# A change to a kernel

A Trainium2 kernel in raw Bass. Each change is traced through the code before it is run; then its result is given, and at the end why.

## The inputs

From the reference program:

~~~python
D_MODEL = 2048
BATCH = 1
SEQ = 256
DEPTH = 2
DEC_BATCH = 1
DEC_SEQ = 32
PAST_LEN = 128
CHUNK = 64
SUB = 16
N_MIXERS = 2
N_HG_LAYERS = (DEPTH + 1) // 2
N_MLA_LAYERS = DEPTH // 2
HG_EXPAND = 128
HG_HEADS = D_MODEL // HG_EXPAND
HG_DK = HG_EXPAND
HG_DV = D_MODEL // HG_HEADS
HG_DIM = HG_HEADS * HG_DK
MLA_HEADS = 16
Q_LORA = 512
KV_LORA = 512
NOPE_DIM = 128
ROPE_DIM = 64
V_DIM = 128
ROPE_BASE = 10000.0
Q_BLOCK = 128
D_FF = 5632
CONV_K = 3
EPS = 1e-6
kernel_name = 'hybrid_hgrn2_mla_convffn_stream_step'
F32 = jnp.float32
_drawn_inputs = setup_inputs
def setup_inputs(seed: int = 0) -> dict:
    key = jax.random.key(seed)
    ks = jax.random.split(key, 24)
    nrm = lambda k, shape, scale: jax.random.normal(k, shape, F32) * scale
    gain = lambda k, shape: 1.0 + 0.05 * jax.random.normal(k, shape, F32)
    return {
        'x_prompt': nrm(ks[0], (BATCH, SEQ, D_MODEL), 1.0),
        'x_sample': nrm(ks[1], (DEC_BATCH, DEC_SEQ, D_MODEL), 1.0),
        'state_hgrn': nrm(ks[2], (N_HG_LAYERS, DEC_BATCH, HG_HEADS, HG_DK, HG_DV), 0.5),
        'cache_ckv': nrm(ks[3], (N_MLA_LAYERS, DEC_BATCH, PAST_LEN, KV_LORA), 1.0),
        'cache_kpe': nrm(ks[4], (N_MLA_LAYERS, DEC_BATCH, PAST_LEN, ROPE_DIM), 1.0),
        'state_conv': nrm(ks[5], (DEPTH, DEC_BATCH, CONV_K - 1, 2 * D_FF), 1.0),
        'norm_w': gain(ks[6], (DEPTH, 4, D_MODEL)),
        'lb_logits': nrm(ks[7], (DEPTH + 1, HG_DIM), 0.1),
        'hgrn_w_in': nrm(ks[8], (N_HG_LAYERS, D_MODEL, 4 * HG_DIM), D_MODEL ** -0.5),
        'hgrn_gnorm_w': gain(ks[9], (N_HG_LAYERS, HG_DV)),
        'hgrn_w_out': nrm(ks[10], (N_HG_LAYERS, HG_HEADS * HG_DV, D_MODEL), (HG_HEADS * HG_DV) ** -0.5),
        'mla_w_down': nrm(ks[11], (N_MLA_LAYERS, D_MODEL, Q_LORA + KV_LORA + ROPE_DIM), D_MODEL ** -0.5),
        'mla_q_norm_w': gain(ks[12], (N_MLA_LAYERS, Q_LORA)),
        'mla_kv_norm_w': gain(ks[13], (N_MLA_LAYERS, KV_LORA)),
        'mla_w_uq': nrm(ks[14], (N_MLA_LAYERS, Q_LORA, MLA_HEADS * (NOPE_DIM + ROPE_DIM)), Q_LORA ** -0.5),
        'mla_w_ukv': nrm(ks[15], (N_MLA_LAYERS, KV_LORA, MLA_HEADS * (NOPE_DIM + V_DIM)), KV_LORA ** -0.5),
        'mla_w_out': nrm(ks[16], (N_MLA_LAYERS, MLA_HEADS * V_DIM, D_MODEL), (MLA_HEADS * V_DIM) ** -0.5),
        'ffn_w_in': nrm(ks[17], (DEPTH, D_MODEL, 2 * D_FF), D_MODEL ** -0.5),
        'ffn_conv_w': nrm(ks[18], (DEPTH, CONV_K, 2 * D_FF), CONV_K ** -0.5),
        'ffn_conv_b': nrm(ks[19], (DEPTH, 2 * D_FF), 0.02),
        'ffn_w_out': nrm(ks[20], (DEPTH, D_FF, D_MODEL), D_FF ** -0.5),
    }
def setup_inputs(seed=0):
    import zlib
    import numpy as np
    out = dict(_drawn_inputs(seed))
    spreads = {}
    factors = {}
    for name, (base, spread) in spreads.items():
        noise = np.random.default_rng([zlib.crc32(name.encode()), seed]).standard_normal(out[name].shape)
        drawn = base * np.exp(spread * noise) if base else spread * noise
        out[name] = __import__('jax').numpy.asarray(drawn.astype(out[name].dtype))
    for name, factor in factors.items():
        out[name] = (out[name] * factor).astype(out[name].dtype)
    return out
~~~

## The kernel

This version passes the check below. Parts that the changes do not touch are left out, as marked.

~~~python
import math
from contextlib import ExitStack
import concourse.bass as bass
from concourse import mybir
F32 = mybir.dt.float32
F32R = mybir.dt.float32r
U32 = mybir.dt.uint32
ALU = mybir.AluOpType
ACT = mybir.ActivationFunctionType
AX_X = mybir.AxisListType.X
P = 128
TP = 256
TS = 32
T = TP + TS
PAST = 128
TK = TP + PAST + TS
EPS = 1e-6
LEVELS = 7
RING = 4
UNITS = 8
LATENT = 4
EXP_LN_SET = 6
# ... lines 23 to 27 left out
def trunk_program(nc, a):
    D = a["x"].shape[1] * P
    KT = D // P
    HEADS = KT
    FT = 2 * (a["w_fo"].shape[2] // P)
    HF = FT // 2
    PAIRS = HEADS // 2
    SCALE = float(P + 64) ** -0.5
# ... lines 36 to 39 left out
    order = [("hgrn_in", HEADS, gemm4, 4), ("hgrn_out", KT // 4, gemm4, 4)]
    for layer in range(2):
# ... lines 42 to 45 left out
        for half in range(2):
            order += [(f"ffn_in{layer}{half}", HF // 2, gemm4, 4), (f"ffn_out{layer}{half}", KT // 4, out4, 4)]
    chunk0, tile0, c, t = {}, {}, 0, 0
    for name, trips, chunks, tiles in order:
# ... lines 50 to 59 left out
    TILES = {name: tiles for name, _, _, tiles in order}
    def chunks_of(phase, i):
        return FIRST[phase] if phase in FIRST and isinstance(i, int) and i == 0 else CHUNKS[phase]
    class Chunk:
        def __init__(self, phase, i, k):
            n = len(CHUNKS[phase])
            at = chunk0[phase] + k
            self.first = isinstance(i, int) and at + i * n < RING
            self.slot = (at + (i * n if isinstance(i, int) else 0)) % RING
            assert isinstance(i, int) or n % RING == 0
            self.number = i * n + at
            if isinstance(i, int):
                self.load = (at + i * n) // RING
            else:
                self.load = i * (n // RING) + at // RING
            self.tile, self.start, self.units = chunks_of(phase, i)[k]
    def tile_number(phase, i, t):
        return i * TILES[phase] + (tile0[phase] + t)
    with ExitStack() as ctx:
        def sb(name, shape, dt=F32):
            return ctx.enter_context(nc.sbuf_tensor(name, shape, dt))
        def sem(name):
            return ctx.enter_context(nc.semaphore(name))
        psum = [ctx.enter_context(nc.psum_tensor(f"bank{n}", [P, 512], F32)) for n in range(5)]
        scores3 = ctx.enter_context(nc.psum_tensor("bank5", [P, 3, 512], F32))
        psum += [scores3[:, n, :] for n in range(3)]
        raw = sb("raw", [P, RING, UNITS * P])
        w_hi = sb("w_hi", [P, RING, UNITS * P], F32R)
        w_lo = sb("w_lo", [P, RING, UNITS * P], F32R)
        X = sb("X", [P, KT, T])
# ... lines 90 to 92 left out
        with ExitStack() as mixer:
            def sbm(name, shape, dt=F32):
                taken["mixer"] += 4 * math.prod(shape[1:])
                return mixer.enter_context(nc.sbuf_tensor(name, shape, dt))
# ... lines 97 to 105 left out
        with ExitStack() as ffn:
            def sbf(name, shape, dt=F32):
                taken["ffn"] += 4 * math.prod(shape[1:])
                return ffn.enter_context(nc.sbuf_tensor(name, shape, dt))
# ... lines 110 to 115 left out
        Y = sb("Y", [P, max(KT, 16), T])
        yt = sb("yt", [P, 4, T])
        ssq = sb("ssq", [P, T])
        ssx = sb("ssx", [P, T])
        ones = sb("ones", [P, P])
# ... lines 121 to 129 left out
        norm_w = sb("norm_w", [P, 2, 4, KT])
# ... lines 131 to 140 left out
        LR, RSA, RSB = small[:, 0, :], small[:, 1, :], small[:, 2, :]
        H_HI = h_hi[:, 0:KT * T].rearrange("p (k t) -> p k t", t=T)
# ... lines 143 to 147 left out
        hi_done, lo_done, chunk_done = sem("hi_done"), sem("lo_done"), sem("chunk_done")
        evacuated = sem("evacuated")
        filled = sem("filled")
        n_sum, n_log, n_rstd = sem("n_sum"), sem("n_log"), sem("n_rstd")
        y_scaled, x_ready = sem("y_scaled"), sem("x_ready")
        x_squared, x_summed = sem("x_squared"), sem("x_summed")
        n_hi, h_ready = sem("n_hi"), sem("h_ready")
# ... lines 155 to 157 left out
        EARLY = [{}, {10: 4, 13: 5}, {10: 4, 13: 5}, {10: 4, 13: 5}]
# ... lines 159 to 167 left out
        def split_hi(act, phase, i, k):
            ch = Chunk(phase, i, k)
            act.wait_ge(loaded[ch.slot], 16 * (ch.load + 1))
            if not ch.first:
                act.wait_ge(chunk_done, ch.number - (RING - 1))
            n = ch.units * P
            act.activation(w_hi[:, ch.slot, 0:n], raw[:, ch.slot, 0:n], ACT.Copy).then_inc(hi_done, 1)
        def split_lo(dve, phase, i, k):
            ch = Chunk(phase, i, k)
            dve.wait_ge(hi_done, ch.number + 1)
            n = ch.units * P
            dve.tensor_tensor(w_lo[:, ch.slot, 0:n], raw[:, ch.slot, 0:n], w_hi[:, ch.slot, 0:n].bitcast(F32),
                              ALU.subtract).then_inc(lo_done, 1)
# ... lines 181 to 195 left out
        def split_next(eng, split, phase, ks):
            if phase in NEXT:
                for k in ks:
                    split(eng, NEXT[phase], 0, k)
        def gemm_chunk(pe, phase, i, k, hi, lo, kt, ready=None):
# ... lines 201 to 204 left out
            bank = psum[(ch.tile + (i * TILES[phase] if isinstance(i, int) else 0)) % 4]
# ... lines 206 to 211 left out
        def last_chunk(phase, i, t):
            return Chunk(phase, i, tile_chunks(phase, i, t)[-1]).number + 1
# ... lines 214 to 274 left out
        on = yt[:, 0, :]
# ... lines 276 to 312 left out
        def hgrn_act(act, j, gemm, main, tail):
# ... lines 314 to 331 left out
            if main:
# ... lines 333 to 335 left out
                act.activation(HG.EX[:, 2 * T:3 * T], graw[:], ACT.Exp, scale=-1.0).then_inc(S["exps"], 1)
# ... lines 337 to 339 left out
                act.activation(HG.SG, HG.SG, ACT.Exp, scale=-1.0).then_inc(S["sigmoids"], 1)
# ... lines 341 to 345 left out
            if tail:
                act.wait_ge(S["o_raw"], t + 1)
                act.activation(o_sq, OV[:, 0:T], ACT.Square).then_inc(S["o_squared"], 1)
# ... lines 349 to 354 left out
            if main:
                act.wait_ge(S["v_turned"], r + 1)
                act.activation(vtok[0:BL, :, :], TR[0:BL, 0:3 * P], ACT.Copy).then_inc(S["v_tok"], 1)
# ... lines 358 to 366 left out
            if main:
# ... lines 368 to 372 left out
                act.activation(halves(key_a, 1)[1], halves(key, 1)[1], ACT.Copy).then_inc(S["odd_ready"], 1)
            if tail:
                act.wait_ge(S["o_summed"], t + 1)
                act.activation(LR, GS[:, 0:T], ACT.Ln, scale=1.0 / P, bias=eps[:, 0:1]).then_inc(S["o_logs"], 1)
                act.wait_ge(S["o_logs"], t + 1)
                act.activation(RSA, LR, ACT.Exp, scale=-0.5).then_inc(S["o_rstd"], 1)
            if gemm:
                act.wait_ge(chunk_done, last_chunk(IN, j, 0))
                if main:
                    act.wait_ge(S["gates"], r + 1)
                act.activation(HG.EX[:, 0:T], psum[0][:, 0:T], ACT.Copy).then_inc(evacuated, 1)
                act.wait_ge(chunk_done, last_chunk(IN, j, 1))
                act.activation(qraw[:], psum[1][:, 0:T], ACT.Copy).then_inc(evacuated, 1)
            if tail:
                act.wait_ge(S["o_ready"], t + 1)
                act.activation(o_hi[:, bass.ds(t, 1), :], on.unsqueeze(1), ACT.Copy).then_inc(S["o_hi"], 1)
        def hgrn_dve(dve, j, gemm, main, tail):
# ... lines 390 to 392 left out
            if tail:
# ... lines 394 to 399 left out
                dve.drain()
                dve.copy_predicated(even, ie.unsqueeze(1).to_broadcast([BL, NB, BL // 2]), scores3[0:BL, :, EVEN:EVEN + 48])
                dve.drain()
                z = dve.copy_predicated(odd, pair_mask[0:BL, :].bitcast(U32).unsqueeze(1).to_broadcast([BL, NB, BL // 2]),
                                        scores3[0:BL, :, A0:A0 + 48])
                for m, groups, c0, lv in ((FINE, FINE_G, A0 + 48, 1), (COARSE, COARSE_G, B0, 3)):
                    for g, at, n in (groups[1], groups[0], groups[2]):
# ... lines 407 to 409 left out
                        dve.drain()
# ... lines 411 to 416 left out
            if main:
# ... lines 418 to 420 left out
                dve.tensor_scalar(fgate[:], HG.SG[:, 0:T], oml[:, bass.ds(r, 1)], lb[:, bass.ds(r, 1)],
                                  ALU.mult, ALU.add).then_inc(S["fgates"], 1)
# ... lines 423 to 428 left out
            if tail:
# ... lines 430 to 438 left out
                dve.scalar_tensor_tensor(out=s_mid[:, 1, :], in0=s_mid[:, 0, :], scalar=HG.EB[:, 2 * BL - 1:2 * BL],
                                         in1=SU[:, P:2 * P], op0=ALU.mult, op1=ALU.add).then_inc(S["second_state"], 1)
                dve.wait_ge(S["second_state"], t + 1)
                dve.scalar_tensor_tensor(out=s_new[:, 0, :], in0=s_mid[:, 1, :], scalar=HG.EB[:, TP - 1:TP],
                                         in1=SU[:, 2 * P:3 * P], op0=ALU.mult, op1=ALU.add).then_inc(S["states"], 1)
            if main:
                dve.wait_ge(S["logf"], r + 1)
                dve.tensor_tensor_scan(HG.B, carry[:], fgate[:], 0.0, ALU.mult, ALU.add).then_inc(S["decays"], 1)
# ... lines 447 to 493 left out
            if tail:
                dve.wait_ge(S["o_hi"], t + 1)
                dve.tensor_tensor(o_lo[:, bass.ds(t, 1), :], on.unsqueeze(1), o_hi[:, bass.ds(t, 1), :].bitcast(F32),
                                  ALU.subtract).then_inc(S["o_done"], 1)
        def hgrn_pe(pe, j, gemm, main, tail):
# ... lines 499 to 538 left out
            if tail:
                pe.wait_ge(S["o_squared"], t + 1)
                pe.matmul(GS[:, 0:T], ones[:], o_sq, start=True, stop=True).then_inc(S["o_summed"], 1)
# ... lines 542 to 564 left out
            if isinstance(j, int) and j == HEADS + 1:
                late(9)
        def hgrn_pool(pool, j):
            for t, x in enumerate((HG.EX[:, 0:T], qraw, vfm, graw)):
                pool.wait_ge(evacuated, tile_number(IN, j, t) + 1)
                pool.tensor_tensor(x, x, RSB, ALU.mult).then_inc(S["scaled"], 1)
        def state_load(eng, t):
            eng.dma_start(s_old[:], a["s_in"][bass.ds(t, 1), :, :].rearrange("h k v -> k (h v)")).then_inc(S["s_loaded"], 16)
        def run_hgrn(eng, step, first):
            first(eng)
            step(eng, 1, True, True, False)
            step(eng, 2, True, True, True)
            with eng.Fori(3, HEADS) as j:
# ... lines 578 to 625 stand in the diff
                    for k in to_split(phase, i, t):
                        split(eng, phase, i, k)
                    if t > 0 or before:
                        drain(eng, phase, i if t else i - 1, t - 1 if t else n - 1)
            trip(0, False)
            if trips > 2:
                with eng.Fori(1, trips) as i:
                    trip(i, True)
# ... lines 634 to 650 stand in the diff
                at_first = ready if ready and Chunk(phase, 0, k).tile == 0 else None
                gemm_chunk(pe, phase, 0, k, hi, lo, kt, at_first)
            if TRIPS[phase] > 1:
                with pe.Fori(1, TRIPS[phase]) as i:
                    for k in range(len(CHUNKS[phase])):
                        gemm_chunk(pe, phase, i, k, hi, lo, kt)
        stages = [(None, (0, 0)), ((0, 1), (0, 2)), ((0, 3), (1, 0)), ((1, 1), (1, 2)), ((1, 3), None)]
        stat = {}
        n = 0
        for s, (post, pre) in enumerate(stages):
            stat[s, "post"] = n
            n += post is not None
            stat[s, "pre"] = n
            n += pre is not None
        SQ = [sq[:], LR]
        def rstd(act, n, bank, out, width):
            act.wait_ge(n_sum, n + 1)
            act.activation(out, bank[:, 0:T], ACT.Ln, scale=1.0 / width, bias=eps[:, 0:1]).then_inc(n_log, 1)
            act.wait_ge(n_log, n + 1)
            act.activation(out, out, ACT.Exp, scale=-0.5).then_inc(n_rstd, 1)
        def load_set(act, number):
            act.add_instruction(mybir.InstLoadActFuncSet(act_func_set_id=number, name=nc.get_next_instruction_name(),
# ... lines 673 to 692 stand in the diff
            load_set(act, EXP_LN_SET)
            split_hi(act, IN, 0, 0)
            split_hi(act, IN, 0, 1)
            act.wait_ge(norm_w_in, 16)
            for k in range(KT):
                if k == KT // 2:
                    split_hi(act, IN, 0, 2)
                    split_hi(act, IN, 0, 3)
                act.wait_ge(x_in[k // 4], 16)
                act.activation(H_HI[:, k, :], X[:, k, :], ACT.Copy, scale=norm_w[:, lb_, wb, k:k + 1]).then_inc(n_hi, 1)
            for k in range(KT):
                if k % 4 == 2:
                    split_hi(act, IN, 0, 4 + k // 4)
                act.activation(Y[:, k, :], X[:, k, :], ACT.Square).then_inc(x_squared, 1)
        def start_dve(dve):
            lb_, wb = stages[0][1]
            split_lo(dve, IN, 0, 0)
            split_lo(dve, IN, 0, 1)
            dve.wait_ge(norm_w_in, 16)
            for k in range(KT):
                if k == KT // 2:
                    split_lo(dve, IN, 0, 2)
                    split_lo(dve, IN, 0, 3)
                dve.wait_ge(n_hi, k + 1)
# ... lines 717 to 747 stand in the diff
                half = KT >> (n + 1)
                if n:
                    dve.wait_ge(x_summed, SUMS * s + n)
                out = ssx[:].unsqueeze(1) if half == 1 else Y[:, 0:half, :]
                dve.tensor_tensor(out, Y[:, 0:half, :], Y[:, half:2 * half, :], ALU.add).then_inc(x_summed, 1)
        rows_done, conv_step, conv_done = sem("f_rows"), sem("f_conv_step"), sem("f_conv")
        f_scaled = sem("f_scaled")
        silu_done, prod_done, g_hi_done, g_done = sem("f_silu"), sem("f_prod"), sem("f_g_hi"), sem("f_g")
        conv_stored = sem("conv_stored")
        NI = HF // 2
        def ffn_base(layer, half):
            return 2 * layer + half
        def f_tile(layer, half, i, t):
            return i * 4 + (ffn_base(layer, half) * NI * 4 + t)
        def f_hid(layer, half, i, jj):
            return i * 2 + (ffn_base(layer, half) * NI * 2 + jj)
        def f_col(half, i, t):
            return i * 4 + (half * NI * 4 + t)
# ... lines 766 to 773 stand in the diff
                        split_hi(act, phase, i, k)
                else:
# ... lines 776 to 785 stand in the diff
                act.activation(cv[:, 2 * jj, :], cv[:, 2 * jj, :], ACT.Silu).then_inc(silu_done, 1)
            def g_top(i, jj):
                act.wait_ge(prod_done, f_hid(layer, half, i, jj) + 1)
                act.activation(g_hi[:, bass.ds(i * 2 + jj, 1), :], prod[:, jj:jj + 1, :], ACT.Copy).then_inc(g_hi_done, 1)
            hi(0)
            if stats:
                for n in range(2):
                    split_hi(act, phase, 1, n)
                    evac(0, n)
                pre_stat_act(act, {0: 1, 2: 3}[ffn_base(layer, half)])
                load_set(act, SILU_SET)
                split_hi(act, phase, 1, 2)
# ... lines 798 to 813 left out
        def ffn_dve(dve, layer, half, i, gemm, prev):
# ... lines 815 to 826 left out
            def conv(i, t):
# ... lines 828 to 834 left out
                dve.tensor_scalar(cv[:, t, :], ext[:, t, 2:EXT], tap(2), tap(3), ALU.mult, ALU.add).then_inc(conv_step, 1)
                dve.wait_ge(conv_step, n * 2 + 1)
                dve.scalar_tensor_tensor(out=cv[:, t, :], in0=ext[:, t, 1:EXT - 1], scalar=tap(1), in1=cv[:, t, :],
                                         op0=ALU.mult, op1=ALU.add).then_inc(conv_step, 1)
                dve.wait_ge(conv_step, n * 2 + 2)
                dve.scalar_tensor_tensor(out=cv[:, t, :], in0=ext[:, t, 0:EXT - 2], scalar=tap(0), in1=cv[:, t, :],
                                         op0=ALU.mult, op1=ALU.add).then_inc(conv_done, 1)
            def gated(i, jj):
                dve.wait_ge(silu_done, f_hid(layer, half, i, jj) + 1)
                dve.wait_ge(conv_done, f_tile(layer, half, i, 2 * jj + 1) + 5)
# ... lines 845 to 847 left out
            def g_rest(i, jj):
                dve.wait_ge(g_hi_done, f_hid(layer, half, i, jj) + 1)
                at = bass.ds(i * 2 + jj, 1)
                dve.tensor_tensor(g_lo[:, at, :], prod[:, jj:jj + 1, :], g_hi[:, at, :].bitcast(F32),
                                  ALU.subtract).then_inc(g_done, 1)
# ... lines 853 to 869 left out
        def ffn_pool(pool, layer, half, i):
            phase = f"ffn_in{layer}{half}"
            for t in range(4):
                pool.wait_ge(evacuated, tile_number(phase, i, t) + 1)
                pool.wait_ge(conv_done, f_tile(layer, half, i, t) + 1)
                pool.tensor_tensor(ext[:, t, 2:2 + TP], yt[:, t, 0:TP], RSB[:, 0:TP], ALU.mult)
                pool.tensor_tensor(ext[:, t, 4 + TP:EXT], yt[:, t, TP:T], RSB[:, TP:T], ALU.mult).then_inc(f_scaled, 1)
                at = bass.ds(f_col(half, i, t), 1)
                pool.tensor_copy(ext[:, t:t + 1, 2 + TP:4 + TP], conv_old[:, layer, at, :])
                pool.wait_ge(f_scaled, f_tile(layer, half, i, t) + 5)
                new = ext[:, t, EXT - 2 * (TS + 2):EXT].rearrange("p (s c) -> p s c", c=TS + 2)[:, :, TS:TS + 2]
                pool.tensor_copy(conv_new[:, at, :].rearrange("p a (s c) -> p (a s) c", c=2), new).then_inc(rows_done, 1)
# ... lines 882 to 895 left out
        m = {n: sem("m_" + n) for n in [
# ... lines 897 to 917 left out
        SC = [psum[5], psum[7]]
        SS = [psum[6], psum[4]]
        LAST = slice(P - TS, P)
        SPANS = [(0, P), (P, TP)]
        PAIR = "pairs"
        KV, CQ = slice(LATENT, 2 * LATENT), slice(0, LATENT)
        def latent_rstd(act, n, bank, out):
            act.wait_ge(m["lat_stat"], n + 1)
            act.activation(out, bank[:, 0:T], ACT.Ln, scale=1.0 / (LATENT * P), bias=eps[:, 0:1]).then_inc(m["lat_log"], 1)
            act.wait_ge(m["lat_log"], n + 1)
            act.activation(out, out, ACT.Exp, scale=-0.5).then_inc(m["lat_rstd"], 1)
        def down_splits(eng, split, ks):
            for k in ks:
                split(eng, "down", 0, k)
        def down_act(act):
            down_splits(act, split_hi, to_split("down", 0, 0))
# ... lines 934 to 942 stand in the diff
            act.wait_ge(chunk_done, Chunk("down", 0, 13).number + 1)
            act.wait_ge(m["cache_in"], 16 * (LATENT + 2))
            act.activation(CK_HI[:, :, TP:TP + PAST], cache, ACT.Copy)
            act.wait_ge(m["kv_scaled"], LATENT)
            act.activation(CK_HI[:, :, 0:TP], Y[:, KV, 0:TP], ACT.Copy)
# ... lines 948 to 954 stand in the diff
                act.activation(CQ_HI[:, k, :], Y[:, k, :], ACT.Copy).then_inc(m["q_hi"], 1)
        def latent_scale(dve, n, ks, scaled):
            dve.wait_ge(m["lat_rstd"], n + 1)
# ... lines 958 to 971 stand in the diff
                dve.tensor_tensor(ssq[:], y, y, ALU.mult).then_inc(m["summed"], 1)
                return
            dve.tensor_tensor(sq[:], y, y, ALU.mult).then_inc(m["squared"], 1)
            dve.wait_ge(m["squared"], t - 1 - (t - 1) // LATENT)
            dve.wait_ge(m["summed"], t - 1)
            dve.tensor_tensor(ssq[:], ssq[:], sq[:], ALU.add).then_inc(m["summed"], 1)
        def down_dve(dve):
            down_splits(dve, split_lo, to_split("down", 0, 0))
# ... lines 980 to 982 left out
            dve.wait_ge(n_rstd, stat[2, "pre"] + 1)
            for t in range(4):
                split_lo(dve, "down", 0, 8 + t)
# ... lines 986 to 990 left out
            dve.tensor_tensor(r2, psum[6][:, 0:T], sin[:], ALU.mult).then_inc(m["kpe_parts"], 1)
            dve.wait_ge(m["kpe_parts"], 1)
            dve.tensor_tensor(kpe[:, 0:TP], r1[:, 0:TP], r2[:, 0:TP], ALU.add)
            dve.tensor_tensor(kpe[:, TP + PAST:TK], r1[:, TP:T], r2[:, TP:T], ALU.add).then_inc(m["kpe_ready"], 1)
# ... lines 995 to 999 left out
            dve.tensor_tensor(CK_LO[:, :, 0:TP], Y[:, KV, 0:TP], CK_HI[:, :, 0:TP].bitcast(F32), ALU.subtract)
            dve.tensor_tensor(CK_LO[:, :, TP + PAST:TK], Y[:, KV, TP:T], CK_HI[:, :, TP + PAST:TK].bitcast(F32),
                              ALU.subtract).then_inc(m["kv_ready"], 1)
            for t in range(5, 9):
                split_next(dve, split_lo, "down", (t - 5,))
                down_out_dve(dve, t)
            latent_scale(dve, 1, range(LATENT), m["q_scaled"])
            for k in range(LATENT):
                dve.wait_ge(m["q_hi"], k + 1)
                dve.tensor_tensor(CQ_LO[:, k, :], Y[:, k, :], CQ_HI[:, k, :].bitcast(F32), ALU.subtract)\
                    .then_inc(m["cq_ready"], 1)
        def down_pe(pe):
            gemm_first(pe, "down", 2)
# ... lines 1013 to 1019 stand in the diff
                    pe.matmul(psum[STAT][:, 0:T], ones[:], ssq[:], start=True, stop=True).then_inc(m["lat_stat"], 1)
        def pair_tile(pe, j, t):
            k, n = (t // 2, t % 2) if t < 4 else (2, 0) if t == 4 else (3, t - 5)
            ch = Chunk(PAIR, j, k)
            if n == 0:
                pe.wait_ge(lo_done, ch.number + 1)
            pe.wait_ge(evacuated, tile_number(PAIR, j, t) - 2)
            width, hi, lo = (TK, CK_HI, CK_LO) if t < 4 else (T, CQ_HI, CQ_LO)
            for u in range(LATENT):
                mm = product(pe, psum[(t + 1) % 4][:, 0:width], ch, n * LATENT + u, hi[:, u, :], lo[:, u, :],
                             u == 0, u == LATENT - 1)
            if t in (1, 3, 4, 6):
                mm.then_inc(chunk_done, 1)
        def pair_evac(act, j, ts):
            dst = {0: kn[0], 1: kn[1], 2: vf[0], 3: vf[1], 4: qp, 5: qn[0], 6: qn[1]}
            for t in ts:
                act.wait_ge(chunk_done, Chunk(PAIR, j, {0: 0, 1: 0, 2: 1, 3: 1, 4: 2, 5: 3, 6: 3}[t]).number + 1)
                act.activation(dst[t], psum[(t + 1) % 4][:, 0:TK if t < 4 else T], ACT.Copy).then_inc(evacuated, 1)
        VT = (psum[0], psum[1])
        def pair_act(act, j, gemm, attn, ahead):
            r = j - 1
            def turned_probs(n):
                if attn:
# ... lines 1043 to 1045 left out
                    act.activation(pt_s[n][:, TS:2 * TS], SS[n][:, 4 * P - TS:4 * P], ACT.Copy).then_inc(m["p_tok"], 1)
# ... lines 1047 to 1059 left out
            if attn:
                for n in range(2):
                    act.wait_ge(m["bounds"], 2 * r + n + 1)
                    for tile, (c0, cn) in enumerate(SPANS):
                        act.activation(pr[n][:, c0:c0 + cn], pr[n][:, c0:c0 + cn], ACT.Exp, bias=nb[:, n, tile:tile + 1],
                                       scale=SCALE, accum_out=sums[:, n, tile:tile + 1])
                for n in range(2):
                    act.activation(pr[n][LAST, 3 * P:PR], SS[n][LAST, 0:160], ACT.Exp, bias=nb[LAST, n, 2:3],
                                   scale=SCALE, accum_out=sums[LAST, n, 2:3]).then_inc(m["probs"], 1)
# ... lines 1069 to 1079 left out
            if gemm:
                for n in range(2):
                    act.wait_ge(m["v_turned"], 2 * j + n + 1)
                    act.activation(vt[n][:, 0:3 * P], VT[n][:, 0:3 * P], ACT.Copy)
                    act.activation(vt[n][LAST, 3 * P:4 * P], VT[n][LAST, 3 * P:4 * P], ACT.Copy).then_inc(m["v_tok"], 1)
            hi(3)
        def pair_dve(dve, j, gemm, attn, ahead):
# ... lines 1087 to 1092 left out
            def out_lo(n):
                if attn:
                    dve.wait_ge(m["o_hi"], 2 * r + n + 1)
                    at = bass.ds(2 * r + n, 1)
                    dve.tensor_tensor(o_lo[:, at, :], (psum[6], psum[4])[n][:, 0:T].unsqueeze(1), o_hi[:, at, :].bitcast(F32),
                                      ALU.subtract).then_inc(m["o_done"], 1)
            if attn:
                dve.wait_ge(m["scores"], 2 * r + 2)
                for n in range(2):
                    dve.tensor_tensor(pr[n][:, 0:3 * P], SC[n][:, 0:3 * P], chunk_mask[:], ALU.add).then_inc(m["masked"], 1)
# ... lines 1103 to 1119 left out
            if gemm:
                dve.wait_ge(m["swapped"], j + 1)
                dve.tensor_tensor(r1, qp, cos[:], ALU.mult)
                dve.tensor_tensor(r2, psum[4][:, 0:T], sin[:], ALU.mult).then_inc(m["rope_parts"], 1)
# ... lines 1124 to 1132 left out
        def pair_pe(pe, j, gemm, attn, ahead):
            r = j - 1
            def turn(n):
                if attn:
                    pe.wait_ge(m["normed"], 2 * r + n + 1)
                    bank = SC[n]
# ... lines 1139 to 1143 left out
            def outputs(n):
                if attn:
# ... lines 1146 to 1149 left out
                    bank = (psum[6], psum[4])[n]
# ... lines 1151 to 1155 left out
                    pe.matmul(bank[:, TP:T], vt[n][:, 3 * P:4 * P], pt_s[n][:, TS:2 * TS], start=False, stop=True).then_inc(m["o_raw"], 1)
# ... lines 1157 to 1171 left out
            first = isinstance(j, int) and j == 0
# ... lines 1173 to 1178 left out
            if first:
                pe.wait_ge(m["summed"], 2 * LATENT)
                pe.matmul(psum[7][:, 0:T], ones[:], ssq[:], start=True, stop=True).then_inc(m["lat_stat"], 1)
# ... lines 1182 to 1189 left out
            pe.wait_ge(evacuated, tile_number(PAIR, j, 4) + 1)
            pe.matmul(psum[4][:, 0:T], swap[:], qp, start=True, stop=True).then_inc(m["swapped"], 1)
# ... lines 1192 to 1194 left out
            for n in range(2):
                pe.wait_ge(evacuated, tile_number(PAIR, j, 3 + n) + 1)
                for c in range(4):
                    at = c * P if c < 3 else TK - P
# ... lines 1199 to 1201 left out
            pe.wait_ge(evacuated, tile_number(PAIR, j, 6) + 1)
# ... lines 1203 to 1209 left out
            for n in range(2):
                for part, (c0, c1, qs, ks) in enumerate(parts):
                    bank = (SC, SC, SS)[part][n]
                    pe.matmul(bank[:, c0:c1], qn[n][:, qs], kn[n][:, ks], start=(part != 1), stop=False,
                              skip_group_check=True)
            for part, (c0, c1, qs, ks) in enumerate(parts):
                for n in range(2):
                    bank, h = (SC, SC, SS)[part][n], slice(64 * n, 64 * n + 64)
# ... lines 1218 to 1226 left out
        y_out = sem("y_out")
        block = ctx.enter_context(nc.Block())
        @block.sync
        def _(sp):
            for k in range(len(CHUNKS[IN])):
                ring_load(sp, a["w_hi_in"], IN, 0, k, chunks_of(IN, 0)[k][0])
                for piece in {0: [0], 1: [1], 3: [2, 3]}.get(k, []):
                    cols = slice(piece * (KT // 4), (piece + 1) * (KT // 4))
                    sp.dma_start(X[:, cols, :], a["x"][:, cols, :]).then_inc(x_in[piece], 16)
# ... lines 1236 to 1238 left out
            def load(w, phase, first):
# ... lines 1240 to 1244 left out
                with sp.Fori(1, TRIPS[phase]) as i:
                    for k in range(len(CHUNKS[phase])):
                        ring_load(sp, w, phase, i, k, i * TILES[phase] + (first + CHUNKS[phase][k][0]))
            load(a["w_ho"], "hgrn_out", 0)
            for layer in range(2):
                if layer == 1:
                    load(a["w_down"], "down", 0)
                    for i in range(PAIRS):
                        for k in range(4):
                            ring_load(sp, a["w_ukv"] if k < 2 else a["w_uq"], PAIR, i, k, i)
                    load(a["w_mo"], "mla_out", 0)
                for half in range(2):
# ... lines 1257 to 1266 stand in the diff
                     (carry[:], a["carry"]), (level_mask_f[:], a["level_mask"]),
                     (conv_w[:], a["conv_w"]), (conv_old[:], a["conv_old"]), (lat_w[:], a["lat_w"]), (swap[:], a["swap"]),
                     (cos[:], a["cos"]), (sin[:], a["sin"]), (chunk_mask[:], a["chunk_mask"])]
            pool.wait_ge(x_in[1], 16)
            for dst, src in loads[:HGRN_CONSTS]:
# ... lines 1272 to 1275 left out
            pool.sem_inc(f_scaled, 4)
            pool.wait_ge(n_rstd, stat[0, "pre"] + 1)
            hgrn_pool(pool, 0)
            with pool.Fori(1, HEADS) as j:
                hgrn_pool(pool, j)
# ... lines 1281 to 1286 stand in the diff
                        pool.dma_start(kpe[64 * n:64 * n + 64, TP:TP + PAST], a["cache_kpe"]).then_inc(m["cache_in"], 16)
                    pool.wait_ge(m["kv_scaled"], LATENT)
                    pool.dma_start(a["o_ckv"], Y[:, LATENT:2 * LATENT, :]).then_inc(m["out_dma"], 16)
                    pool.wait_ge(m["kpe_ready"], 1)
                    pool.dma_start(a["o_kpe"][:, 0:TP], kpe[0:64, 0:TP]).then_inc(m["out_dma"], 16)
                    pool.dma_start(a["o_kpe"][:, TP:T], kpe[0:64, TP + PAST:TK]).then_inc(m["out_dma"], 16)
                    pool.wait_ge(m["out_dma"], 48)
# ... lines 1294 to 1299 stand in the diff
                        ffn_pool(pool, layer, half, i)
                pool.wait_ge(rows_done, (layer + 1) * NI * 8)
                pool.dma_start(a["o_conv"][layer], conv_new[:]).then_inc(conv_stored, 16)
            pool.wait_ge(conv_stored, 32)
        @block.scalar
        def _(act):
            act.dma_start(norm_w[:], a["norm_w"]).then_inc(norm_w_in, 16)
# ... lines 1307 to 1309 left out
            def first(act):
# ... lines 1311 to 1314 left out
                act.wait_ge(chunk_done, last_chunk(IN, 0, 0))
                act.activation(HG.EX[:, 0:T], psum[0][:, 0:T], ACT.Copy).then_inc(evacuated, 1)
                act.wait_ge(chunk_done, last_chunk(IN, 0, 1))
                act.activation(qraw[:], psum[1][:, 0:T], ACT.Copy).then_inc(evacuated, 1)
            run_hgrn(act, hgrn_act, first)
            run_out_act(act, "hgrn_out")
            norm_act(act, 1)
            for layer in range(2):
                if layer == 1:
                    down_act(act)
                    run_pairs(act, pair_act)
                    run_out_act(act, "mla_out")
                    norm_act(act, 3)
                for half in range(2):
                    run_ffn_in(act, ffn_act, layer, half)
                    run_out_act(act, f"ffn_out{layer}{half}")
# ... lines 1331 to 1337 stand in the diff
            def first(dve):
                for k in range(4, 8):
                    split_lo(dve, IN, 0, k)
                square_sum(dve, 0)
                dve.memset(lev[:, 0, :], 0.0)
# ... lines 1343 to 1348 left out
                dve.tensor_tensor(pair_mask, level_mask_f[:, 0, 0:BL // 2],
                                  ident[:, 0:BL].rearrange("p (s two) -> p s two", two=2)[:, :, 1], ALU.add)
# ... lines 1351 to 1359 left out
                dve.tensor_tensor(lbt[:, 1, :], lbt[:, 1, :], lbt[:, 2, :], ALU.add).then_inc(steps, 1)
                dve.wait_ge(steps, 3)
                dve.tensor_tensor(lbt[:, 3, :], lbt[:, 0, :], lbt[:, 1, :], ALU.add).then_inc(steps, 1)
# ... lines 1363 to 1390 left out
        def _(pe):
# ... lines 1392 to 1407 left out
def kernel(x_prompt, x_sample, state_hgrn, cache_ckv, cache_kpe, state_conv, norm_w, lb_logits, hgrn_w_in, hgrn_gnorm_w,
# ... lines 1409 to 1415 left out
    KT = D // P
# ... lines 1417 to 1419 left out
    HF = FT // 2
    lora = LATENT * P
    def rows(w):
        return w.reshape(-1, P, w.shape[-1]).transpose(1, 0, 2)
    def tiles(w, kt=None):
# ... lines 1425 to 1470 left out
        half = 2 ** l
# ... lines 1472 to 1496 left out
~~~

## The check

Each version is built for the chip and then run in the instruction-level simulator with its race detector on. The run must end, and the outputs must be finite and agree with the reference within bounds. A version can fail by a data race, a semaphore race, a deadlock, NaN or inf, wrong values, a read of memory that it has not written, or a refusal by the build. The simulator fills memory that was never written with NaN and refuses most reads of bytes that still belong to an earlier tile.

## Change 1, to the kernel above

~~~diff
--- before.py
+++ after.py
@@ -578,48 +578,46 @@
                 step(eng, j, True, True, True)
             step(eng, HEADS, False, True, True)
             step(eng, HEADS + 1, False, False, True)
-        y_kept, y_squared = sem("y_kept"), sem("y_squared")
+        y_squared, sums_done, y_done = sem("y_squared"), sem("sums_done"), sem("y_done")
         sq = sb("sq", [P, T])
-        y_done = sem("y_done")
-        y_count = {}
-        sq_count = {}
-        n_kept = n_sq = 0
-        n_done = 4
-        for name, trips, _, tiles in order:
-            if "out" in name or "down" in name:
-                mode = {"hgrn_out": "only", "mla_out": "only", "down": "first"}.get(name)
-                mode = mode or ("first" if name.endswith("0") else "add")
-                y_count[name] = (n_done, n_kept, n_sq, mode)
-                n_done += trips * tiles
-                n_kept += trips * tiles if mode == "add" else 0
-                n_sq += trips * tiles if mode != "first" else 0
         TRIPS = {name: trips for name, trips, _, _ in order}
+        NORMED = {"hgrn_out": (0, 1), "ffn_out01": (0, 3), "mla_out": (1, 1), "ffn_out11": (1, 3)}
+        FROM_BANK = ("hgrn_out", "mla_out")
+        def norm_index(phase):
+            return list(NORMED).index(phase)
         def out_act(act, phase, i, t):
-            act.wait_ge(chunk_done, last_chunk(phase, i, t))
-            n = y_count[phase][0] + t
-            if "ffn" in phase and isinstance(i, int) and i == 0 and t == 0:
-                act.wait_ge(f_scaled, f_tile(int(phase[-2]), int(phase[-1]), NI, 0) + 4)
-            act.wait_ge(y_done, i * TILES[phase] + (n - 3))
-            act.activation(yt[:, t % 4, :], psum[t % 4][:, 0:T], ACT.Copy).then_inc(evacuated, 1)
-        def out_dve(dve, phase, i, t, col):
-            done0, kept0, sq0, mode = y_count[phase]
-            n = TILES[phase]
-            dve.wait_ge(evacuated, tile_number(phase, i, t) + 1)
-            ycol = Y[:, bass.ds(col, 1), :]
-            if mode == "first":
-                dve.tensor_copy(ycol, yt[:, t % 4:t % 4 + 1, :]).then_inc(y_done, 1)
+            ycol = Y[:, bass.ds(out_col(phase, i, t), 1), :]
+            bank = psum[t % 4][:, 0:T].unsqueeze(1)
+            if phase not in NORMED:
+                act.wait_ge(chunk_done, last_chunk(phase, i, t))
+                act.activation(ycol, bank, ACT.Copy).then_inc(evacuated, 1)
                 return
-            dve.wait_ge(y_done, i * n + (done0 + t))
-            if mode == "add":
-                dve.tensor_tensor(ycol, ycol, yt[:, t % 4:t % 4 + 1, :], ALU.add).then_inc(y_kept, 1)
-                dve.wait_ge(y_kept, i * n + (kept0 + t + 1))
-                dve.tensor_tensor(sq[:].unsqueeze(1), ycol, ycol, ALU.mult).then_inc(y_squared, 1)
+            at = norm_index(phase)
+            layer, which = NORMED[phase]
+            weight = norm_w[:, layer, which, bass.ds(out_col(phase, i, t), 1)]
+            if not (isinstance(i, int) and i == 0 and t == 0):
+                act.wait_ge(sums_done, i * TILES[phase] + ((KT - 1) * at + t))
+            if phase in FROM_BANK:
+                act.wait_ge(chunk_done, last_chunk(phase, i, t))
+                act.activation(sq[:].unsqueeze(1), bank, ACT.Square).then_inc(y_squared, 1)
+                act.activation(ycol, bank, ACT.Copy, scale=weight).then_inc(evacuated, 1)
             else:
-                dve.tensor_copy(ycol, yt[:, t % 4:t % 4 + 1, :])
-                dve.tensor_tensor(sq[:], yt[:, t % 4, :], yt[:, t % 4, :], ALU.mult).then_inc(y_squared, 1)
-            dve.wait_ge(y_squared, i * n + (sq0 + t + 1))
-            dve.tensor_tensor(ssq[:], ssq[:], sq[:], ALU.add).then_inc(y_done, 1)
-        def run_out(eng, phase, split, drain):
+                act.wait_ge(evacuated, tile_number(phase, i, t) + 1)
+                act.activation(sq[:].unsqueeze(1), ycol, ACT.Square).then_inc(y_squared, 1)
+                act.activation(ycol, ycol, ACT.Copy, scale=weight)
+        def out_dve(dve, phase, i, t):
+            if phase not in NORMED:
+                return
+            at = norm_index(phase)
+            if phase not in FROM_BANK:
+                ycol = Y[:, bass.ds(out_col(phase, i, t), 1), :]
+                dve.wait_ge(chunk_done, last_chunk(phase, i, t))
+                dve.tensor_tensor(ycol, ycol, psum[t % 4][:, 0:T].unsqueeze(1), ALU.add).then_inc(evacuated, 1)
+            if isinstance(i, int) and out_col(phase, i, t) == KT - 1:
+                return
+            dve.wait_ge(y_squared, i * TILES[phase] + (KT * at + t + 1))
+            dve.tensor_tensor(ssq[:], ssq[:], sq[:], ALU.add).then_inc(sums_done, 1)
+        def run_out(eng, phase, split, drain, ahead=lambda: None):
             trips, n = TRIPS[phase], TILES[phase]
             def trip(i, before):
                 for t in range(n):
@@ -634,17 +632,20 @@
             elif trips == 2:
                 trip(1, True)
             split_next(eng, split, phase, (0, 1, 2))
+            ahead()
             drain(eng, phase, trips - 1, n - 1)
-            split_next(eng, split, phase, (3,))
+            if phase not in NORMED:
+                split_next(eng, split, phase, (3,))
         def out_col(phase, i, t):
             return i * TILES[phase] + t
         def run_out_act(act, phase):
-            run_out(act, phase, split_hi, out_act)
+            ahead = (lambda: load_set(act, EXP_LN_SET)) if phase in NORMED and phase not in FROM_BANK else lambda: None
+            run_out(act, phase, split_hi, out_act, ahead)
         def run_out_dve(dve, phase):
-            if y_count[phase][3] != "first":
+            if phase in NORMED:
                 dve.memset(ssq[:], 0.0).then_inc(filled_ssq, 1)
-                dve.wait_ge(filled_ssq, 1 + [p for p in y_count if y_count[p][3] != "first"].index(phase))
-            run_out(dve, phase, split_lo, lambda e, ph, i, t: out_dve(e, ph, i, t, out_col(ph, i, t)))
+                dve.wait_ge(filled_ssq, 1 + norm_index(phase))
+            run_out(dve, phase, split_lo, out_dve)
         filled_ssq = sem("filled_ssq")
         def run_out_pe(pe, phase, hi, lo, kt, first=0, ready=None):
             for k in range(first, len(CHUNKS[phase])):
@@ -673,20 +674,26 @@
                                                          engine=mybir.EngineType.Activation))
         def pre_stat_act(act, s):
             rstd(act, stat[s, "pre"], psum[STAT], RSB, D)
+        def row_groups(s):
+            if stages[s][1]:
+                return [(0, 1), (1, 1)] + [(k, 2) for k in range(2, KT, 2)]
+            return [(k, 4) for k in range(0, KT - 4, 4)] + [(KT - 4, 2), (KT - 2, 2)]
         def norm_act(act, s):
             post, pre = stages[s]
-            load_set(act, EXP_LN_SET)
             if post:
                 rstd(act, stat[s, "post"], psum[4], RSA, D)
             if pre:
                 lb_, wb = pre
-                for k in range(KT):
-                    q = KT * s + k
-                    act.wait_ge(x_ready, KT * (s - 1) + k + 1)
-                    act.activation(H_HI[:, k, :], X[:, k, :], ACT.Copy, scale=norm_w[:, lb_, wb, k:k + 1]).then_inc(n_hi, 1)
-                    act.activation(Y[:, k, :], X[:, k, :], ACT.Square).then_inc(x_squared, 1)
-                    if k in EARLY[s]:
-                        split_hi(act, NORM_OF[s], 0, EARLY[s][k])
+                split_hi(act, NORM_OF[s], 0, 3)
+                for k0, n in row_groups(s):
+                    rows = range(k0, k0 + n)
+                    for k in rows:
+                        act.wait_ge(x_ready, KT * (s - 1) + k + 1)
+                        act.activation(H_HI[:, k, :], X[:, k, :], ACT.Copy, scale=norm_w[:, lb_, wb, k:k + 1]).then_inc(n_hi, 1)
+                    act.activation(Y[:, k0:k0 + n, :], X[:, k0:k0 + n, :], ACT.Square).then_inc(x_squared, n)
+                    for k in rows:
+                        if k in EARLY[s]:
+                            split_hi(act, NORM_OF[s], 0, EARLY[s][k])
         NORM_OF = [IN, "ffn_in00", "down", "ffn_in10"]
         def start_act(act):
             lb_, wb = stages[0][1]
@@ -717,31 +724,36 @@
                 dve.scalar_tensor_tensor(out=H_LO[:, k, :], in0=X[:, k, :], scalar=norm_w[:, lb_, wb, k:k + 1],
                                          in1=H_HI[:, k, :].bitcast(F32), op0=ALU.mult, op1=ALU.subtract).then_inc(h_ready, 1)
         def norm_pe(pe, s):
-            last = [p for p in y_count][{1: 0, 2: 2, 3: 4, 4: 6}[s]]
-            done0 = y_count[last][0] + TRIPS[last] * TILES[last]
-            pe.wait_ge(y_done, done0)
-            pe.matmul(psum[4][:, 0:T], ones[:], ssq[:], start=True, stop=True).then_inc(n_sum, 1)
+            pe.wait_ge(sums_done, (KT - 1) * s)
+            pe.matmul(psum[4][:, 0:T], ones[:], ssq[:], start=True, stop=False)
+            pe.wait_ge(y_squared, KT * s)
+            pe.matmul(psum[4][:, 0:T], ones[:], sq[:], start=False, stop=True).then_inc(n_sum, 1)
         def norm_dve(dve, s):
             post, pre = stages[s]
+            groups = row_groups(s)
             if post:
-                la, wa = post
                 dve.wait_ge(n_rstd, stat[s, "post"] + 1)
-            for k in range(KT + 3):
-                if post and k < KT:
-                    dve.scalar_tensor_tensor(out=Y[:, k, :], in0=Y[:, k, :], scalar=norm_w[:, la, wa, k:k + 1], in1=RSA,
-                                             op0=ALU.mult, op1=ALU.mult).then_inc(y_scaled, 1)
-                if post and 1 <= k <= KT:
-                    dve.wait_ge(y_scaled, KT * (s - 1) + k)
-                    dve.tensor_tensor(X[:, k - 1, :], X[:, k - 1, :], Y[:, k - 1, :], ALU.add).then_inc(x_ready, 1)
-                if pre and k >= 3:
-                    lb_, wb = pre
-                    c = k - 3
+            def lower(g):
+                lb_, wb = pre
+                k0, n = groups[g]
+                for c in range(k0, k0 + n):
                     dve.wait_ge(n_hi, KT * s + c + 1)
                     dve.scalar_tensor_tensor(out=H_LO[:, c, :], in0=X[:, c, :], scalar=norm_w[:, lb_, wb, c:c + 1],
                                              in1=H_HI[:, c, :].bitcast(F32), op0=ALU.mult, op1=ALU.subtract)\
                         .then_inc(h_ready, 1)
                     if c in EARLY[s]:
+                        dve.wait_ge(lo_done, Chunk(NORM_OF[s], 0, 3).number + 1)
                         split_lo(dve, NORM_OF[s], 0, EARLY[s][c])
+            for g, (k0, n) in enumerate(groups):
+                rows = slice(k0, k0 + n)
+                dve.tensor_tensor(Y[:, rows, :], Y[:, rows, :], RSA.unsqueeze(1).to_broadcast([P, n, T]), ALU.mult)\
+                    .then_inc(y_scaled, n)
+                dve.wait_ge(y_scaled, KT * (s - 1) + k0 + n)
+                dve.tensor_tensor(X[:, rows, :], X[:, rows, :], Y[:, rows, :], ALU.add).then_inc(x_ready, n)
+                if pre and g > 0:
+                    lower(g - 1)
+            if pre:
+                lower(len(groups) - 1)
         def square_sum(dve, s):
             dve.wait_ge(x_squared, KT * (s + 1))
             for n in range(SUMS):
@@ -766,8 +778,6 @@
         def ffn_act(act, layer, half, i, gemm, prev):
             phase = f"ffn_in{layer}{half}"
             stats = half == 0 and isinstance(i, int) and i == 0
-            before = {(0, 0): "hgrn_out", (0, 1): "ffn_out00", (1, 0): "mla_out", (1, 1): "ffn_out10"}[layer, half]
-            y_before = y_count[before][0] + TRIPS[before] * TILES[before]
             def hi(t):
                 if gemm:
                     for k in to_split(phase, i, t):
@@ -776,10 +786,7 @@
                     split_next(act, split_hi, phase, ([0], [1], [2, 3])[t])
             def evac(i, t):
                 act.wait_ge(chunk_done, last_chunk(phase, i, t))
-                if isinstance(i, int) and i == 0:
-                    act.wait_ge(y_done, y_before)
-                else:
-                    act.wait_ge(f_scaled, f_tile(layer, half, i, t) + 1)
+                act.wait_ge(f_scaled, f_tile(layer, half, i, t) + 1)
                 act.activation(yt[:, t, :], psum[t][:, 0:T], ACT.Copy).then_inc(evacuated, 1)
             def silu(i, jj):
                 act.wait_ge(conv_done, f_tile(layer, half, i, 2 * jj) + 5)
@@ -934,9 +941,9 @@
             pre_stat_act(act, 2)
             for t in range(4):
                 split_hi(act, "down", 0, 8 + t)
-                out_act(act, "down", 0, t)
+                down_out_act(act, t)
             down_splits(act, split_hi, (12, 13))
-            out_act(act, "down", 0, 4)
+            down_out_act(act, 4)
             down_splits(act, split_hi, (14, 15))
             latent_rstd(act, 0, psum[STAT], RSA)
             down_splits(act, split_hi, (16, 17))
@@ -948,7 +955,7 @@
             act.activation(CK_HI[:, :, TP + PAST:TK], Y[:, KV, TP:T], ACT.Copy).then_inc(m["kv_hi"], 1)
             for t in range(5, 9):
                 split_next(act, split_hi, "down", (t - 5,))
-                out_act(act, "down", 0, t)
+                down_out_act(act, t)
             latent_rstd(act, 1, psum[7], RSB)
             for k in range(LATENT):
                 act.wait_ge(m["q_scaled"], k + 1)
@@ -958,14 +965,18 @@
             for k in ks:
                 dve.scalar_tensor_tensor(out=Y[:, k, :], in0=Y[:, k, :], scalar=lat_w[:, k // LATENT, k % LATENT:k % LATENT + 1],
                                          in1=(RSB, RSA)[k // LATENT], op0=ALU.mult, op1=ALU.mult).then_inc(scaled, 1)
+        def down_out_act(act, t):
+            act.wait_ge(chunk_done, last_chunk("down", 0, t))
+            if t >= 4:
+                act.wait_ge(y_done, t - 3)
+            act.activation(yt[:, t % 4, :], psum[t % 4][:, 0:T], ACT.Copy).then_inc(evacuated, 1)
         def down_out_dve(dve, t):
-            done = y_count["down"][0] + t
             y = Y[:, DOWN[t], :]
             dve.wait_ge(evacuated, tile_number("down", 0, t) + 1)
             dve.tensor_tensor(y, yt[:, t % 4, :], RSB, ALU.mult).then_inc(y_done, 1)
             if t == 0:
                 return
-            dve.wait_ge(y_done, done + 1)
+            dve.wait_ge(y_done, t + 1)
             if t == 1 + LATENT:
                 dve.wait_ge(m["lat_stat"], 1)
             if (t - 1) % LATENT == 0:
@@ -1013,7 +1024,7 @@
             for k in range(8, len(CHUNKS["down"])):
                 gemm_chunk(pe, "down", 0, k, H_HI, H_LO, KT)
                 if k == 8:
-                    pe.wait_ge(y_done, y_count["down"][0] + 1)
+                    pe.wait_ge(y_done, 1)
                     pe.matmul(psum[6][:, 0:T], swap[:], Y[:, 2 * LATENT, :], start=True, stop=True).then_inc(m["swapped_k"], 1)
                 if k == 11:
                     pe.wait_ge(m["summed"], LATENT)
@@ -1257,10 +1268,10 @@
                     load(a["w_fi"], f"ffn_in{layer}{half}", (2 * layer + half) * 2 * HF)
                     load(a["w_fo"], f"ffn_out{layer}{half}", (2 * layer + half) * KT)
             sp.wait_ge(S["s_stored"], 32 * HEADS)
-            for k in range(KT):
-                sp.wait_ge(x_ready, KT * 3 + k + 1)
-                sp.dma_start(a["o_y"][:, k, :], X[:, k, :]).then_inc(y_out, 16)
-            sp.wait_ge(y_out, 16 * KT)
+            for k, n in row_groups(4):
+                sp.wait_ge(x_ready, KT * 3 + k + n)
+                sp.dma_start(a["o_y"][:, k:k + n, :], X[:, k:k + n, :]).then_inc(y_out, 16)
+            sp.wait_ge(y_out, 16 * len(row_groups(4)))
         @block.gpsimd
         def _(pool):
             loads = [(lbl[:], a["lbl"]), (gnorm_w[:], a["gnorm_w"]), (ident[:], a["ident"]),
@@ -1281,6 +1292,7 @@
             pool.wait_ge(consts_in, 16 * (len(loads) - HGRN_CONSTS))
             for layer in range(2):
                 if layer == 1:
+                    split_lo(pool, "down", 0, 3)
                     pool.wait_ge(x_summed, 3 * SUMS)
                     pool.dma_start(cache, a["cache"]).then_inc(m["cache_in"], 16 * LATENT)
                     for n in range(2):
@@ -1294,6 +1306,7 @@
                     pool.wait_ge(conv_stored, 16)
                 for half in range(2):
                     if half == 0:
+                        split_lo(pool, f"ffn_in{layer}0", 0, 3)
                         pool.wait_ge(n_rstd, stat[2 * layer + 1, "pre"] + 1)
                     ffn_pool(pool, layer, half, 0)
                     with pool.Fori(1, NI) as i:
@@ -1331,7 +1344,7 @@
                 norm_act(act, 2 if layer == 0 else 4)
         @block.vector
         def _(dve):
-            dve.memset(ones[:], 1.0).then_inc(y_done, 4)
+            dve.memset(ones[:], 1.0)
             dve.memset(eps[:], EPS).then_inc(filled, 1)
             start_dve(dve)
             steps = sem("lb_steps")
~~~

### Trace

1. Inventory, in diff order.
 - Output phases: `y_kept` and `y_count` go; `sums_done` and `norm_index` come. ACT writes `Y` and `sq`. DVE adds banks into `Y` in ffn_out01 and ffn_out11 and increments `evacuated`.
 - `run_out`: gains `ahead()`; a NORMED phase no longer splits chunk 3.
 - Activation sets: `load_set(EXP_LN_SET)` moves out of `norm_act`.
 - `norm_act`/`norm_dve`: `row_groups`, increments of n, ACT splits chunk 3, new `lo_done` wait before EARLY splits.
 - `norm_pe`: two matmuls into `psum[4]`.
 - ffn `evac`: always waits on `f_scaled`.
 - Down phase: own `down_out_act`; `y_done` counts from 0.
 - SP: five output DMAs. Pool: three chunk-3 `split_lo` calls. DVE: `ones` memset loses its increment.

2. Output counts, KT=16. For at=0, tile g, ACT waits `sums_done >= g`; DVE has then added tiles 0..g-1. Tile 1 waits 1, tile 8 (i=2, t=0) waits 8, tile 15 waits 15. DVE waits `y_squared >= g+1`. Column 15 is drained with integer i=3, t=3 and returns, so DVE gives 15 sums per phase and ACT gives 16 squares. The Fori drain at t=0 uses i-1, at most 2, so it never meets column 15. The next phase starts at 15 and 16, matching `(KT-1)*at` and `KT*at`.

3. Is `sq` overwritten while read? Tile g's Square follows sum g-1. The last `sq` is read by the second matmul of `norm_pe`, whose `n_sum` ACT awaits in `rstd`. First is start=True with ssq, second start=False with sq, same 288 columns: the total is complete. The next ssq memset on DVE follows its `n_rstd` wait. These close.

4. Does DVE read a `Y` column before ACT's in-place weighting? `y_squared` precedes that Copy, but `norm_dve` waits `n_rstd`, incremented by a later ACT instruction. ScalarE is strict FIFO, and the increment sits on an engine instruction. In ffn_out01 ACT awaits `evacuated` before squaring, so DVE's addition is finished.

5. `evacuated` now has two incrementers. ACT's last evac of ffn_in01 reaches DVE through Pool's scaling, the convolution, `g` and PE's `chunk_done`. DVE's last evac in ffn_out01 is awaited by ACT before later down evacuations. The engines alternate by phase, ordered.

6. `yt`: ffn evac of tile N waits `f_scaled >= N+1`. With the preload of 4, that means Pool finished tile N-4; N=0 waits 1, N=4 waits 5. Down tiles 0..3 write `yt` after Pool's old reads through ffn_out01 and the norm; tiles 4..8 wait y_done 1..5. Consistent with PE's `y_done >= 1`.

7. Tables: start loads EXP_LN, and hgrn_out keeps it. ffn_in00 loads SILU; ffn_out01 reloads EXP_LN before its last drain; pairs and mla_out keep it; ffn_in10 loads SILU and ffn_out11 restores. Copy and Square are used across either set. No Ln or Exp meets the wrong set.

8. Norm groups: with pre, (0,1),(1,1),(2,2)...(14,2), 16 rows; s=4 gives 4,4,4,2,2. `x_ready`, `y_scaled` and `x_squared` advance by n. ACT's EARLY split at row 10 follows H_HI of rows 10 and 11; DVE can lower rows through 10, so PE's first chunk is not cut off. SP waits 48+k+n, then 80 on `y_out`. The last group waits 64.

9. Chunk 3 legality: Pool's subtraction has SBUF operands only, which GPSIMD may access. ACT's split of chunk 3 first waits `chunk_done` for the slot's old user, and Pool waits `hi_done >= n3+1`. The data of chunk 3 is safe.

10. What orders `lo_done`? For ffn_in00 call the chunks n0..n3. DVE increments for n0, n1, n2; Pool increments for n3. The next pair is ordered: DVE waits `lo_done >= n3+1` before chunk 4. Is Pool's increment ordered after DVE's three?
 - Pool needs `hi_done >= n3+1`. ACT does that split in `norm_act` after `rstd(... "post")`, which waits `n_sum`.
 - `n_sum` needs `sums_done >= 15` and `y_squared >= 16`.
 - In hgrn_out, DVE drains tile 14 (the 15th sum), then runs `split_next(... (0, 1, 2))`, and the drain of column 15 returns at once. All three low splits come after DVE's last signal that PE awaits.
 - ACT's own last Square and `rstd` need nothing from those splits.
 Pool's layer-0 path before `split_lo(pool, "ffn_in00", 0, 3)` has constants and HGRN work only in the printed lines. No edge leads from DVE's split of n2 to Pool's n3.

11. Consequence by count. Let `lo_done` be n0. If DVE is held after n0 and n1, Pool's increment makes the value n2+1 while `w_lo` of n2 is unwritten. Any wait at n2+1, such as the consumer convention visible in `pair_tile` (`lo_done, ch.number + 1`), can be met by Pool or by DVE. The exact wait inside `gemm_chunk` and the wait in `ring_load` are left out. An earlier `h_ready` wait on PE could shield PE, since those increments follow DVE's splits; that line is not visible.

12. Same question elsewhere. ffn_out01 to down: DVE's last bank addition follows its splits of 0..2, ACT waits on it through `evacuated`, so Pool is ordered. mla_out to ffn_in10: FROM_BANK again, same gap as step 10. In ordinary timing ACT's Square, Copy, Ln, Exp and 1024-column split take longer than DVE's remaining subtraction, so values would normally come out right; only the ordering is missing.

13. Weighing. Counts, `sq`, `Y`, banks and tables close. The one opening is `lo_done`, incremented by DVE and Pool with no order between them after hgrn_out and mla_out. A race detector is expected to object to the semaphore before any value is wrong. Doubt remains because the consumer waits are not printed.

Verdict before the run: it fails with a semaphore race (chance of passing: 39 in 100).

### Result

The version failed with a semaphore race.

~~~text
SemaphoreRace: Pool (I-1454) increments semaphore 112:lo_done from 163 to 164 and is not ordered after SP (I-253)'s wait for it >= 161, which can be met by DVE (I-5459) (incremented it to 161) and also by this update: on hardware the wait may pass after either.
~~~

## Trying a fix

Step 10 found this missing order: DVE's I-5459 brings lo_done to 161, Pool's I-1454 takes it from 163 to 164, and SP's wait for 161 is the one that the message names. Pool must first wait for n3, here 163; its one call serves both ffn_in00 and ffn_in10.

~~~diff
--- before.py
+++ after.py
@@ -1307,4 +1307,5 @@
                 for half in range(2):
                     if half == 0:
+                        pool.wait_ge(lo_done, Chunk(f"ffn_in{layer}0", 0, 3).number)
                         split_lo(pool, f"ffn_in{layer}0", 0, 3)
                         pool.wait_ge(n_rstd, stat[2 * layer + 1, "pre"] + 1)
~~~

The new wait is met only when DVE has made its increments for chunks 0, 1 and 2, so Pool's increment comes after every one that an earlier wait counts. DVE passes to chunk 4 only after Pool's. No cycle appears: those three DVE splits need nothing from Pool. The down call is already ordered, as step 12 says. The remaining risk is a second fault in the many other lines of the change. Chance of passing: 83 in 100.

The patched version passed the check.

The run confirms that the one wait on Pool removes the race. It does not show the outcome on a chip, where the patched version was not run. This cures the fault: Pool's update now follows DVE's three. What it gives up is that Pool's chunk-3 subtraction can no longer overlap DVE's splits of chunks 0 to 2. The `down` call stayed as it was and passed, already ordered as step 12 argued.

## Why change 1 failed

The message gives the rule: a wait must not be meetable by an unordered second update. For a wait for at least a count, an uncounted increment is safe once it is ordered after the wait or after the increments that the wait counted. Before the change, DVE split chunk 3 itself in `split_next(eng, split, phase, (3,))`, so one engine made every increment in queue order.

A chip has the same missing order: if the exposed wait is the slot-reuse guard, which is likely but left out, a late DVE could let SP overwrite `raw` before it is read. This needs unusual timing (not run).

The trace in hindsight. The forecast was right, and step 10 decided it. Step 10 found the missing order between DVE and Pool; the exposed SP wait and the instruction numbers come from the message. Step 11 rested on left-out lines: it leaned towards the PE consumer and only named `ring_load`; the result shows that an SP wait is affected, so a shield on PE would not have helped. The message does not show whether a wait of PE was exposed too. Step 12 holds for `down`: being ordered after DVE's splits is enough, without an order after SP's waits, and the patched version passed with that call unchanged. The similar gap that step 12 names after mla_out is closed in the patched version by the same added line, which both layers run.

To carry over. When work that increments a counting semaphore moves to a second engine, check, for each wait on a lower value, that the new engine's increment is ordered after the wait or after the increments that the wait counts. Where it is ordered after neither, it can meet that wait too early, unless an earlier wait already shows the waiting engine that the counted increments have been made.
